# A change to a kernel

A Trainium2 kernel in raw Bass. Each change is traced through the code before it is run; then its result is given, and at the end why.

## The inputs

From the reference program:

~~~python
D_MODEL = 1024
BATCH = 1
SEQ = 1024
DEPTH = 1
MIX_WIDTH = D_MODEL
PLE_DIM = 256
DA_WIDTH = MIX_WIDTH // 2
DA_HEADS = 4
DA_V_DIM = DA_WIDTH // DA_HEADS
DA_HEAD_DIM = DA_V_DIM // 2
ROT_DIM = DA_HEAD_DIM // 4
ROPE_THETA = 500000.0
Q_BLOCK = 128
HG_WIDTH = MIX_WIDTH - DA_WIDTH
HG_HEADS = 4
HG_KEY_DIM = HG_WIDTH // HG_HEADS
HG_VAL_DIM = HG_WIDTH // HG_HEADS
CHUNK = 64
D_FF = 2816
CONV_WIDTH = 3
EPS = 1e-6
IN_SPLIT_SIZES = (
    DA_HEADS * 2 * DA_HEAD_DIM,
    DA_HEADS * 2 * DA_HEAD_DIM,
    DA_HEADS * DA_V_DIM,
    HG_HEADS * HG_KEY_DIM,
    HG_HEADS * HG_KEY_DIM,
    HG_HEADS * HG_KEY_DIM,
    HG_HEADS * HG_VAL_DIM,
    HG_HEADS * HG_VAL_DIM,
)
IN_COLS = sum(IN_SPLIT_SIZES)
IN_SPLIT_POINTS = tuple(int(c) for c in np.cumsum(IN_SPLIT_SIZES)[:-1])
HEAD_DIM = 64
CONV_HEADS = 4
ATTN_HEADS = 8
SGU_HEADS = 4
CONV_W = CONV_HEADS * HEAD_DIM
ATTN_W = ATTN_HEADS * HEAD_DIM
SGU_W = SGU_HEADS * HEAD_DIM
D_MIX = CONV_W + ATTN_W + SGU_W
def setup_inputs(seed=0):
    out = dict(first_inputs(seed))
    for name, value in second_inputs(seed + 1).items():
        if name != "x":
            out[name + "_2"] = value
    return out
def setup_inputs(seed=0):
    import zlib
    import numpy as np
    out = dict(_drawn_inputs(seed))
    spreads = {}
    factors = {'lam_q1': 64.0,
     'hg_lb_gamma': 3.104,
     'ffn_conv_b': 5.149,
     'norm_ple_g': 6.537,
     'q_norm_g_2': 5.144,
     'k_norm_g_2': 7.132,
     'sgu_norm_g_2': 6.376,
     'sgu_b_2': 4.696,
     'norm3_g_2': 36.358}
    for name, (base, spread) in spreads.items():
        noise = np.random.default_rng([zlib.crc32(name.encode()), seed]).standard_normal(out[name].shape)
        drawn = base * np.exp(spread * noise) if base else spread * noise
        out[name] = jnp.asarray(drawn.astype(out[name].dtype))
    for name, factor in factors.items():
        out[name] = (out[name] * factor).astype(out[name].dtype)
    return out
~~~

## The kernel

This version passes the check below. Parts that the changes do not touch are left out, as marked.

~~~python
import itertools
from contextlib import ExitStack
import numpy as np
import concourse.bass as bass
from concourse import mybir
F32 = mybir.dt.float32
F32R = mybir.dt.float32r
I32 = mybir.dt.int32
ALU = mybir.AluOpType
ACT = mybir.ActivationFunctionType
AX_X = mybir.AxisListType.X
P = 128
T = 1024
HALF = 512
KT = 8
FT = 22
FT2 = 32
PT = 2
# ... lines 19 to 22 left out
HEADS = 4
# ... lines 24 to 45 left out
U_DA = 0
U_HG = U_DA + 3 * HEADS
U_OUT = U_HG + 5 * HEADS
U_OUTH = U_OUT + KT
U_PLE = U_OUTH + KT
# ... lines 51 to 54 left out
U_SU = U_CV1 + 3
U_OUT2 = U_SU + 2
U_PLE2 = U_OUT2 + KT
# ... lines 58 to 71 left out
Q_MIX, Q_FFN, Q_PLE, Q_1, Q_2, Q_3 = range(0, 6 * KT, KT)
H_MIX, H_PLE, H_1, H_3 = range(0, 4 * KT, KT)
E_A22, E_S1, E_S3, E_A11, E_S2, E_A12, E_S4 = range(7)
B_OF = ("T4", "T1", "T3", "B11", "T2", "B21", "B22")
BANK = (0, 1, 2, 3, 4, 3, 4)
BANK_FIRST = (0, 4, 1, 6, 5, 6, 5)
PRE = 5
# ... lines 79 to 84 stand in the diff
        self.entry0, self.full0, self.pair0, self.group0 = entry0, full0, pair0, group0
        self.n_pairs = groups * pairs
        self.first_due, self.second_due = DUE[turn]
        self.full = 7 * self.n_pairs + 2 * KT * groups
        self.kinds = []
        for q in range(self.n_pairs):
# ... lines 91 to 100 left out
        self.before = [max([m for m in range(n) if self.slot[m] == self.slot[n]], default=None)
                       for n in range(self.entries)]
    def begins(self, q):
        return q % self.pairs == 0 and q > 0
    def place(self, e):
        return self.slot[e - self.entry0]
# ... lines 107 to 109 left out
    def entry(self, q, i):
        return self.entry0 + self.index["pair", q, i]
    def down_entry(self, g, c):
        return self.entry0 + self.index["down", g, c]
    def emb_entry(self, v, h):
        return self.entry0 + self.index["emb", v, h]
    def done(self, q, i):
        return self.full0 + 7 * q + i + 1 + 2 * KT * self.downs_before(q, i)
    def down_done(self, g, n):
        pairs = 7 * self.pairs * (g + 1) + (PRE if g + 1 < self.groups else 0)
        return self.full0 + pairs + 2 * KT * g + n + 1
# ... lines 121 to 124 left out
def first_loads(ff, q, g=None, c=None):
    before = 0 if ff is FF1 else FF1.n_pairs + 2 * FF1.groups
# ... lines 127 to 129 left out
    groups = 0 if q == 0 else (q - 1) // ff.pairs
    return before + q + 1 + 2 * groups
DUE = ((E_S3, E_A11), (E_A22, E_S1))
FF1 = Plan(0, G1, 2, 0, 0, 0, 0, (1, 3, 0, 2), (2, 3, 0, 1), 19)
FF2 = Plan(1, G2, 1, FF1.entries, FF1.full, FF1.n_pairs, G1, (0, 2, 1, 3), (0, 1, 2, 3), 13)
# ... lines 135 to 137 left out
def half_no(u, hf):
    return 2 * u + hf + 1
# ... lines 140 to 142 left out
def filling(u0, n, slots, nk=KT, first=0, end=None):
# ... lines 144 to 183 left out
def bass_two_blocks(nc, io):
    ctx = ExitStack()
    with ctx:
        def at(name, cols, off, dt=F32, parts=P):
            shape = [parts, *cols] if isinstance(cols, tuple) else [parts, cols]
            return nc.alloc_sbuf_tensor_at(name, shape, dt, offset=SBUF_BASE + off)
        def sem(name):
            return ctx.enter_context(nc.semaphore(name))
        KB = 1024
        a_hi = at("a_hi", (KT, T), 0, F32R)
# ... lines 194 to 198 left out
        w_raw = at("w_raw", (2, T), 160 * KB)
        w_hi = at("w_hi", (2, T), 168 * KB, F32R)
        w_lo = at("w_lo", (2, T), 176 * KB, F32R)
        rstd = at("rstd", T, 184 * KB)
        TMP = 188 * KB
        pad_a = at("pad_a", (2, 1032), TMP)
        sq = at("sq", (2, 1032), TMP)
        c_buf = at("c_buf", T, TMP + 8256)
        ss = at("ss", T, TMP + 8256 + 4096)
# ... lines 208 to 221 left out
        S0 = 64 * KB
        xpart = [at(f"part{k}", T, (16 + 4 * k if k < 4 else 32 + 4 * k) * KB) for k in range(KT)]
# ... lines 224 to 281 left out
        gv = at("gv", (2, T), S0 + 20 * KB)
        gu = at("gu", (2, T), TMP)
        gvt = at("gvt", (2, KT, P), S0 + 48 * KB)
# ... lines 285 to 293 stand in the diff
        fsq2 = at("fsq2", (2, T), S0 + 8 * KB)
        fss = at("fss", (2, T), S0 + 48 * KB)
        class Operands:
            def __init__(self, name, places, hidden):
                self.comb = [[at(f"{name}_comb{n}{j}", (4, HALF), pl[n] * KB, F32R) for n in range(2)]
                             for j, pl in enumerate(places)]
                self.stage = [at(f"{name}_stage{j}", (4, HALF), pl[1] * KB) for j, pl in enumerate(places)]
                self.lower = [[at(f"{name}_lower{n}{j}", T, pl[2 + n] * KB, F32R) for n in range(2)]
                              for j, pl in enumerate(places)]
                self.first = [[at(f"{name}_first{n}{j}", HALF, pl[4 + n] * KB, F32R) for n in range(2)]
                              for j, pl in enumerate(places)]
                self.hidden = [[at(f"{name}_hid{n}{t}", T, hidden[n][t] * KB, F32R) for t in range(NB)]
                               for n in range(2)]
            def block(self, name, j, low):
                if name == "B11":
                    return self.first[j][low][:, :]
                if name in ("B21", "B22"):
# ... lines 311 to 320 stand in the diff
        pad = at("pad", 1032, TMP)
        uv = at("uv", (2, HALF), TMP + 4128)
        uv_row = uv[:, :, :].rearrange("p a b -> p (a b)")
        conv = at("conv", T, TMP + 8256 + 4096)
        def ring(tile, r):
            return tile[:, r // 2, r % 2 * HALF:(r % 2 + 1) * HALF]
# ... lines 327 to 333 left out
        w_in = [sem(f"w_in{s}") for s in range(2)]
        w_hi_done = sem("w_hi_done")
        w_split = sem("w_split")
        acc_full = sem("acc_full")
        acc_free = sem("acc_free")
        x_in = [sem(f"x_in{k}") for k in range(KT)]
        x_out = sem("x_out")
        out_done = sem("out_done")
        h_hi = sem("h_hi")
        h_lo = sem("h_lo")
        sq_ready = sem("sq_ready")
        ss_ready = sem("ss_ready")
# ... lines 346 to 419 left out
        e_hi_done = sem("e_hi_done")
        e_lo = sem("e_lo")
        f_full = sem("f_full")
# ... lines 423 to 427 left out
        t_lo = sem("t_lo")
# ... lines 429 to 431 left out
        hid_ready = sem("hid_ready")
        hid_sq = sem("hid_sq")
        hid_hi = sem("hid_hi")
# ... lines 435 to 441 stand in the diff
        lam_ready = sem("lam_ready")
        g_ready = sem("g_ready")
        ho_mm = sem("ho_mm")
# ... lines 445 to 457 left out
        def _(sp_):
# ... lines 459 to 509 left out
            def weights(name, u0, n, cols=(T, T), first=0, skip=0):
                src = io[name]
                def load(i, s, u):
                    sp_.wait_ge(w_split, u - 1)
                    sp_.dma_start(w_raw[:, s, 0:cols[s]],
                                  src[bass.ds(2 * i + s + skip, 1), :, 0:cols[s]].rearrange("u p n -> (u p) n")
                                  ).then_inc(w_in[s], 16)
# ... lines 517 to 534 stand in the diff
                elif i == 0:
                    sp_.wait_ge(s_ready, 4 * (n - 1) + 3)
                elif i == 1:
                    sp_.wait_ge(s_ready, 4 * (n - 1) + 4)
                elif i == 2:
                    sp_.wait_ge(e_lo, ff.entry(q - 1, E_S3) + 1)
                else:
                    sp_.wait_ge(e_lo, ff.entry(q - 1, E_A22) + 1)
# ... lines 543 to 548 stand in the diff
                if c == 0 and ff.group0 + g:
                    sp_.wait_ge(e_lo, (ff.down_entry(g - 1, 2) if g else FF1.down_entry(G1 - 1, 2)) + 1)
                elif c == 1 and last and ff.begins(q):
                    sp_.wait_ge(e_lo, ff.down_entry(g - 1, 3) + 1)
                elif c == 1:
                    sp_.wait_ge(s_ready, 4 * (ff.pair0 + q) + 3)
                elif c >= 2:
                    sp_.wait_ge(e_lo, ff.down_entry(g, c - 2) + 1)
                src = io[name][g, :, c * HALF:(c + 1) * HALF]
                if c % 2:
                    sp_.dma_start(quarter[0], src).then_inc(quarter_in[0], 16)
                else:
                    sp_.dma_start(chunk[:, :], src).then_inc(chunk_in, 16)
            def load_emb(ff, name, v, h):
                if v:
                    sp_.wait_ge(e_lo, ff.emb_entry(0, h) + 1)
                elif h:
                    sp_.wait_ge(e_lo, ff.entry(ff.n_pairs - 1, E_A22) + 1)
                    sp_.wait_ge(s_ready, 4 * (ff.pair0 + ff.n_pairs - 1) + 1)
                else:
                    sp_.wait_ge(e_lo, ff.entry(ff.n_pairs - 1, E_S3) + 1)
# ... lines 570 to 579 stand in the diff
                    if ff.begins(q):
                        load_chunk(ff, second, g - 1, 0)
                    if q + 1 < ff.n_pairs:
                        load_quarter(ff, first, q + 1, 3)
                        load_quarter(ff, first, q + 1, 2)
# ... lines 585 to 598 stand in the diff
                    load_emb(ff, emb_name, 1, h)
                for u in range(u0, u0 + 2):
                    sp_.wait_ge(e_lo, (ff.emb_entry(1, 1) if u > u0 else ff.down_entry(ff.groups - 1, 3)) + 1)
                    sp_.dma_start(w_raw[:, u % 2, :], io[emb_name][NE + u - u0]).then_inc(w_in[u % 2], 16)
            feed_forward_weights(FF1, "w_gu", "w_dn", "p", "w_ple", U_PLE)
            weights("w_ple", U_PLE, KT, first=1, skip=NE)
# ... lines 605 to 610 left out
        def _(pool):
# ... lines 612 to 618 left out
            def split(u0, n, cols=(T, T)):
# ... lines 620 to 640 left out
                else:
                    with pool.Fori(0, n // 2, 1) as i:
                        for s in range(2):
                            one_unit(u0 + 2 * i + s, s, u0 // 2 + i, False)
            def sums_of_squares(q, k):
                pool.wait_ge(sq_ready, q + k + 1)
                if k:
                    pool.wait_ge(ss_ready, q + k)
# ... lines 649 to 675 stand in the diff
                        pool.wait_ge(quarter_in[i], 16 * (n + 2 * ff.turn + 1))
# ... lines 677 to 722 stand in the diff
            mm = nc.tensor.matmul
            def k_step(u, hf, k, s, hi, lo, nk, bank=None, free=None):
                bank = hf if bank is None else bank
                if k == 0 and hf == 0:
                    pe.wait_ge(w_split, u + 1)
                if k == 0 and free is not None:
                    pe.wait_ge(acc_free, free)
                elif k == 0 and bank == hf and not (isinstance(u, int) and half_no(u, hf) <= 2):
                    pe.wait_ge(acc_free, half_no(u, hf) - 2)
                cols = slice(hf * HALF, hf * HALF + HALF)
                wh, wl = w_hi[:, s, k * P:(k + 1) * P], w_lo[:, s, k * P:(k + 1) * P]
# ... lines 734 to 756 left out
            def gated_half(u, hf, k):
# ... lines 758 to 762 left out
                cols = slice(hf * HALF, hf * HALF + HALF)
                wh, wl = w_hi[:, u % 2, k * P:(k + 1) * P], w_lo[:, u % 2, k * P:(k + 1) * P]
# ... lines 765 to 798 left out
            def product_step(ff, of, q, i, j, bank, start, stop, done):
                r = ff.place(ff.entry(q, i))
                w = slice(j * P, (j + 1) * P)
                wh, wl = ring(w_hi, r)[:, w], ring(w_lo, r)[:, w]
                hi, lo = of.block(B_OF[i], j, 0), of.block(B_OF[i], j, 1)
                mm(ps[:, bank, :], wh, hi, start=start, stop=False, skip_group_check=True)
                mm(ps[:, bank, :], wh, lo, start=False, stop=False, skip_group_check=True)
                last = mm(ps[:, bank, :], wl, hi, start=False, stop=stop, skip_group_check=True)
                if done:
                    last.then_inc(f_full, 1)
# ... lines 809 to 823 left out
            def downward(ff, of, g):
                for c in range(4):
                    r = ff.place(ff.down_entry(g, c))
                    pe.wait_ge(e_lo, ff.down_entry(g, c) + 1)
                    for t in range(2):
                        for hf in range(2):
# ... lines 830 to 833 left out
                            cols = slice(hf * HALF, (hf + 1) * HALF)
                            for k in range(NB):
# ... lines 836 to 838 left out
                                wh, wl = ring(w_hi, r)[:, w], ring(w_lo, r)[:, w]
# ... lines 840 to 843 left out
                            last.then_inc(f_full, 1)
            def embed(ff, v):
                n = ff.pair0 + ff.n_pairs - 1
                for h in range(2):
                    r = ff.place(ff.emb_entry(v, h))
                    pe.wait_ge(e_lo, ff.emb_entry(v, h) + 1)
                    for t in range(2):
                        for hf in range(2):
# ... lines 852 to 854 left out
                            else:
                                pe.wait_ge(f_read, 7 * n + 5)
                            if e == KT:
# ... lines 858 to 883 stand in the diff
                product(ff, of, 0, 5)
                pe.wait_ge(acc_free, half_no(u_last, 1))
                st_bcast(n_stat, 1, 2)
                product(ff, of, 0, 6)
                for q in range(1, ff.n_pairs):
                    for i in range(7):
                        if i == PRE and ff.begins(q):
                            downward(ff, of, q // ff.pairs - 1)
                        product(ff, of, q, i)
                embed(ff, 0)
                downward(ff, of, ff.groups - 1)
                embed(ff, 1)
# ... lines 896 to 1257 left out
        def _(dve):
# ... lines 1259 to 1266 left out
            def col(name, j=0, n=1):
                return vec[:, bass.ds(VEC[name] + j, n)]
# ... lines 1269 to 1282 left out
            def prep(q, k, gain, xk, h):
                dve.wait_ge(h_hi, h + k + 1)
                stt(a_lo[:, k, :], xk, gain, a_hi[:, k, :].bitcast(F32), ALU.mult,
                    ALU.subtract).then_inc(h_lo, 1)
                dve.wait_ge(sq_ready, q + k + 1)
                if q + k:
                    dve.wait_ge(ss_ready, q + k)
                tt(ss[:, :], ss[:, :], sq[:, k % 2, 0:T], ALU.add).then_inc(ss_ready, 1)
# ... lines 1291 to 1396 left out
            def low(h, t, m):
                dve.wait_ge(qk_high, 4 * h + 2 * (1 - t) + m + 1)
                r, o = slice(64 * m, 64 * m + 64), slice(64 * (1 - m), 64 * (1 - m) + 64)
                hi = (dkk if t else dqs)[h % 2][m][r, :].bitcast(F32)
                ins = tt(dkl[h % 2][r, :] if t else dqs[h % 2][m][o, :], dq[h % 2][r, t, :], hi, ALU.subtract)
                if m:
                    ins.then_inc(qk_low, 1)
# ... lines 1404 to 1470 left out
            for h in range(HEADS):
# ... lines 1472 to 1482 left out
                def decay_pairs(l):
                    src, first = decays(l)
# ... lines 1485 to 1517 left out
                def decay(l, g):
                    hs, n = 1 << l, HALF >> (l + 1)
                    src, first = decays(l)
# ... lines 1521 to 1590 left out
            def staged(of, jj, gain):
# ... lines 1592 to 1599 left out
                stt(t4, b[:, 0:HALF], g4, t2, ALU.mult, ALU.subtract).then_inc(t_stage, 1)
            def lows(of, which, jj, gain):
                k, k4 = jj, jj + KPAIR
                t0 = 3 * (KPAIR * which + jj)
                dve.wait_ge(t_hi, t0 + 1)
                stt(of.first[jj][1][:, :], x[:, k, 0:HALF], col(gain, k), of.first[jj][0][:, :].bitcast(F32),
                    ALU.mult, ALU.subtract).then_inc(t_lo, 1)
                dve.wait_ge(t_hi, t0 + 2)
                stt(of.lower[jj][1][:, :], x[:, k4, :], col(gain, k4), of.lower[jj][0][:, :].bitcast(F32),
                    ALU.mult, ALU.subtract).then_inc(t_lo, 1)
# ... lines 1610 to 1615 stand in the diff
                    step(stt(x[:, k, :], x[:, k, :], col("final", k), rstd[:, :], ALU.mult, ALU.mult))
                nc.vector.memset(ss[:, :], 0.0).then_inc(ss_zero, 1)
                dve.wait_ge(xf_ready, 2)
# ... lines 1619 to 1626 stand in the diff
                    elif n in (1, 3):
                        staged(of, n // 2, gain)
                    elif n == 5:
                        dve.wait_ge(b_free, 1)
                        staged(of, 2, gain)
# ... lines 1632 to 1637 stand in the diff
                dve.wait_ge(f_full, ff.down_done(g, n))
                tt(x[:, u, c], ps[:, 5 + (2 * KT * (ff.group0 + g) + n) % 3, :], x[:, u, c],
                   ALU.add).then_inc(x_add, 1)
            def last_down(ff, h, gain):
                g = ff.groups - 1
                def low(k):
                    dve.wait_ge(h_hi, h + k + 1)
                    stt(a_lo[:, k, :], x[:, k, :], col(gain, k), a_hi[:, k, :].bitcast(F32), ALU.mult,
                        ALU.subtract).then_inc(h_lo, 1)
                dve.wait_ge(hid_lo, NB * (ff.group0 + g) + NB)
                nc.vector.memset(ss[:, :], 0.0).then_inc(ss_zero, 1)
# ... lines 1649 to 1672 left out
            def hidden_low(of, n, k, src):
                dve.wait_ge(hid_hi, n + 1)
                tt(of.hidden[1][k][:, :], src, of.hidden[0][k][:, :].bitcast(F32), ALU.subtract).then_inc(hid_lo, 1)
# ... lines 1676 to 1681 left out
            nc.vector.memset(ss[:, :], 0.0).then_inc(ss_zero, 1)
            for n in range(KT):
                k = KORD[n]
                dve.wait_ge(acc_free, half_no(U_OUT + n, 1))
                add_to_x(U_OUTH + n, k, xpart[n], 2 * (n % 2))
                dve.wait_ge(acc_free, half_no(U_OUTH + n, 1))
                if n % 2:
                    staged(of1, n // 2, "norm_ffn")
# ... lines 1690 to 1695 stand in the diff
            def gated_tile(q):
                n = 7 * q
                bk = BANK if q else BANK_FIRST
                gate = pad[:, 1:T + 1]
                some = adds(FF1, q)
# ... lines 1701 to 1791 left out
            def weights(p, n, hh):
                _, _, w, masked = SEGS[n]
                s = NSEG * p + n
                a = sa[:, 2 * (s % 2) + hh, 0:w]
                dve.wait_ge(sa_done, 2 * s + hh + 1)
                if masked:
                    step(tt(a[:, w - P:w], a[:, w - P:w], ctri[:, :], ALU.mult))
                dve.wait_ge(scanned, 2 * s + hh + 1)
                if s >= 2:
                    dve.wait_ge(sw_tr, 2 * (s - 2) + hh + 1)
                top = T if masked else T - SEGS[n - 1][2]
                tt(sw[:, 2 * (s % 2) + hh, 0:w], a, srem[:, hh, top - w + 1:top + 1],
                   ALU.mult).then_inc(sw_ready, 1)
# ... lines 1805 to 1906 left out
        def _(act):
            def av(out, in_, f, **kw):
                return nc.scalar.activation(out, in_, f, **kw)
# ... lines 1910 to 1917 left out
            def col(name, j=0, n=1):
                return vec[:, VEC[name] + j:VEC[name] + j + n]
            def dcol(name, j=0, n=1):
                return der[:, DER[name] + j:DER[name] + j + n]
            def prep(q, k, gain, xk):
                av(a_hi[:, k, :], xk, ACT.Copy, scale=gain).then_inc(h_hi, 1)
                if q + k >= 2:
                    act.wait_ge(ss_ready, q + k - 1)
                av(sq[:, k % 2, 0:T], xk, ACT.Square).then_inc(sq_ready, 1)
# ... lines 1927 to 2041 left out
            for h in range(HEADS):
# ... lines 2043 to 2077 left out
                act.wait_ge(acc_free, half_no(u + 4, 1))
                av(hg[:, :], hg[:, :], ACT.Silu).then_inc(silu_done, 1)
                act.wait_ge(ho_mm, h + 1)
                av(mix[:, HEADS + h, :], banks(6), ACT.Copy).then_inc(ho_out, 1)
                act.wait_ge(ho_out, h + 1)
                av(hkd_flat, mix[:, HEADS + h, :], ACT.Square).then_inc(o_sq, 1)
            st_sqrt(N_HG + HEADS - 1, 8)
            def rounded(first, last, m):
                act.wait_ge(mix_ready, m)
                for k in range(first, last):
                    av(b_hi[:, k, :], mix[:, k, :], ACT.Copy).then_inc(f_hi, 1)
            def load_x(source):
# ... lines 2090 to 2098 stand in the diff
                    act.wait_ge(ss_ready, q + n - 1)
                av(sq[:, n % 2, 0:T], x[:, KORD[n], :], ACT.Square).then_inc(sq_ready, 1)
            def highs(of, jj, gain):
                av(of.first[jj][0][:, :], x[:, jj, 0:HALF], ACT.Copy, scale=col(gain, jj)).then_inc(t_hi, 1)
                av(of.lower[jj][0][:, :], x[:, jj + KPAIR, :], ACT.Copy, scale=col(gain, jj + KPAIR)).then_inc(t_hi, 1)
            def output_weights_high(u, cols):
                act.wait_ge(w_split, u)
                act.wait_ge(w_in[u % 2], 16 * (u // 2 + 1))
                act.wait_ge(acc_full, half_no(u - 2, 1))
                av(w_hi[:, u % 2, 0:cols], w_raw[:, u % 2, 0:cols], ACT.Copy).then_inc(w_hi_done, 1)
# ... lines 2109 to 2118 stand in the diff
                av(emb[k][:, hf * HALF:(hf + 1) * HALF], ps[:, 2 * (e // KT) + e % 3, :], ACT.Copy).then_inc(e_out, 1)
            def entry_high(ff, e):
                if e >= ff.entry0 + ff.entries:
# ... lines 2122 to 2124 left out
                if before is not None:
                    held, a, b = ff.kinds[before]
                    if held == "pair":
                        act.wait_ge(f_full, ff.done(a, b))
                    elif held == "down":
                        act.wait_ge(f_full, ff.down_done(a, 4 * b + 3))
# ... lines 2131 to 2133 left out
                if kind == "emb":
                    act.wait_ge(quarter_in[2 + i], 16 * ff.emb_loads(q))
                    src = quarter[2 + i]
                elif kind == "down" and i % 2:
                    act.wait_ge(quarter_in[0], 16 * first_loads(ff, None, q, i))
                    src = quarter[0]
                elif kind == "down":
                    act.wait_ge(chunk_in, 16 * (2 * (ff.group0 + q) + i // 2 + 1))
                    src = chunk[:, :]
                elif i == E_A11:
                    act.wait_ge(quarter_in[0], 16 * first_loads(ff, q))
                    src = quarter[0]
                elif i == E_A12:
                    act.wait_ge(quarter_in[1], 16 * (n + 1))
                    src = quarter[1]
                elif i == E_A22:
                    act.wait_ge(quarter_in[3], 16 * (n + 2 * ff.turn + 1))
                    src = quarter[3]
                elif i == E_S3:
                    act.wait_ge(s_ready, 4 * n + 2)
                    src = quarter[2]
                else:
                    act.wait_ge(s_ready, 4 * n + {E_S1: 1, E_S2: 3, E_S4: 4}[i])
                    src = asum[:, :]
# ... lines 2158 to 2174 left out
            def squared_high(q, k):
                n = FF1.n_pairs + NB * q + k
                src = uv_row if k else pad[:, 0:T]
                act.wait_ge(hid_ready, n + 1)
                av(src, src, ACT.Square).then_inc(hid_sq, 1)
                act.wait_ge(hid_sq, NB * q + k + 1)
                av(of2.hidden[0][k][:, :], src, ACT.Copy).then_inc(hid_hi, 1)
            def feed_forward(ff, first_part, second_part, n_stat):
                for q in range(ff.n_pairs):
                    for i in range(7):
                        if i == PRE and ff.begins(q):
                            for c in range(4):
                                entry_high(ff, ff.down_entry(q // ff.pairs - 1, c) + 4)
                        if q and i == ff.first_due:
                            first_part(q - 1)
                        if q and i == ff.second_due:
# ... lines 2191 to 2198 stand in the diff
                        if q == 0 and i == E_A12:
                            keep_rstd(n_stat + 1, 2)
            def last_down(ff, q, gain, u0):
                e = ff.down_entry(ff.groups - 1, 0)
# ... lines 2203 to 2214 stand in the diff
                av(w_hi[:, 1, :], w_raw[:, 1, :], ACT.Copy).then_inc(w_hi_done, 1)
            output_weights_high(U_OUTH, HALF)
            mix_high(KT - 1, mg_hi[3][:, :])
            output_weights_high(U_OUTH + 1, HALF)
# ... lines 2219 to 2239 stand in the diff
            leave_embedding(0, 1)
            gelu(n_last)
            leave_embedding(0, 2)
            leave_embedding(0, 3)
            entry_high(FF1, FF1.down_entry(G1 - 1, 2))
# ... lines 2245 to 2383 left out
            entry_high(FF2, FF2.entry0 + 1)
            highs(of2, 2, "norm2")
            combined_high(of2, 1, 2)
            act.wait_ge(acc_full, half_no(U_OUT2 + KT - 1, 1))
            entry_high(FF2, FF2.entry0 + 2)
# ... lines 2389 to 2397 stand in the diff
            leave_embedding(1, 0)
            leave_embedding(1, 1)
            squared_high(n_last, 1)
            for n in range(2, KT):
                leave_embedding(1, n)
# ... lines 2403 to 2432 left out
def kernel(**inputs):
# ... lines 2434 to 2440 left out
    def cols(a, n):
# ... lines 2442 to 2449 left out
    vecs = {
# ... lines 2451 to 2454 left out
        "qn": cols(np.tile(v["q_norm_g_2"][0], 2), 1), "kn": cols(np.tile(v["k_norm_g_2"][0], 2), 1),
# ... lines 2456 to 2469 left out
    arrays["w_mix"] = tiles(v["w_in"][0], order)
    kord = list(KORD)
    arrays["w_out"] = np.concatenate([tiles(v["w_out"][0][:HALF], kord), tiles(v["w_out"][0][HALF:], kord)], 0)
# ... lines 2473 to 2494 left out
    io = {k: nc.dram_tensor(f"in_{k}", a.shape, mybir.dt.from_np(a.dtype), kind="ExternalInput").ap()
          for k, a in arrays.items()}
    io["out"] = nc.dram_tensor("out_x", (P, KT, T), F32, kind="ExternalOutput").ap()
# ... lines 2498 to 2501 left out
~~~

## The check

Each version is built for the chip and then run in the instruction-level simulator with its race detector on. The run must end, and the outputs must be finite and agree with the reference within bounds. A version can fail by a data race, a semaphore race, a deadlock, NaN or inf, wrong values, a read of memory that it has not written, or a refusal by the build. The simulator fills memory that was never written with NaN and refuses most reads of bytes that still belong to an earlier tile.

## Change 1, to the kernel above

~~~diff
--- before.py
+++ after.py
@@ -79,6 +79,7 @@
 COMB = {"T4": 0, "T1": 1, "T3": 2, "T2": 3}
 KORD = (0, 4, 1, 5, 2, 6, 3, 7)
 KPAIR = KT // 2
+SQ_POOL = (4, 6)
 class Plan:
     def __init__(self, turn, groups, pairs, entry0, full0, pair0, group0, order, late_order, switch):
         self.turn, self.groups, self.pairs = turn, groups, pairs
@@ -285,9 +286,9 @@
         gw = at("gw", (4, P), S0 + 32 * KB)
         gb = at("gb", (2, P), S0 + 34 * KB)
         gmask = at("gmask", P, S0 + 35 * KB)
-        p_raw = at("p_raw", (PT, T), S0 + 32 * KB)
+        p_raw = [at(f"p_raw{k}", T, S0 + o * KB) for k, o in enumerate((32, 56))]
         e_hi = at("e_hi", (PT, T), S0 + 40 * KB, F32R)
-        e_lo_ = at("e_lo_", (PT, T), S0 + 32 * KB, F32R)
+        e_lo_ = [at(f"e_lo_{k}", T, S0 + o * KB, F32R) for k, o in enumerate((32, 56))]
         emb = [at(f"emb{k}", T, S0 + 4 * k * KB) for k in range(KT)]
         fsq = at("fsq", (2, T), S0 + 40 * KB)
         rstd_f = at("rstd_f", T, S0 + 60 * KB)
@@ -311,10 +312,10 @@
                     c = HALF * (name == "B22")
                     return self.lower[j][low][:, c:c + HALF]
                 return self.comb[j][low][:, COMB[name], :]
-        of1 = Operands("fa", ((0, 8, 32, 36, 40, 42), (16, 24, 76, 44, 84, 86), (48, 104, 120, 92, 124, 126),
+        of1 = Operands("fa", ((0, 8, 32, 36, 40, 42), (120, 24, 76, 44, 84, 86), (48, 104, 16, 92, 20, 22),
                               (56, 96, 64, 68, 72, 74)), ((88, 80), (112, 116)))
-        of2 = Operands("fb", ((0, 8, 16, 20, 24, 26), (28, 36, 44, 48, 52, 54), (56, 64, 72, 76, 96, 98),
-                              (104, 120, 80, 84, 100, 102)), ((88, 92), (112, 116)))
+        of2 = Operands("fb", ((0, 8, 16, 20, 24, 26), (28, 36, 44, 48, 52, 54), (56, 96, 72, 76, 64, 66),
+                              (104, 120, 80, 84, 68, 70)), ((88, 92), (112, 116)))
         quarter = [w_raw[:, i // 2, i % 2 * HALF:(i % 2 + 1) * HALF] for i in range(4)]
         chunk = at("chunk", HALF, TMP + 8256 + 2048)
         asum = at("asum", HALF, TMP + 8256)
@@ -435,7 +436,7 @@
         hid_lo = sem("hid_lo")
         f_hi = sem("f_hi")
         f_lo = sem("f_lo")
-        p_in = sem("p_in")
+        p_in = [sem(f"p_in{k}") for k in range(PT)]
         p_hi = sem("p_hi")
         p_lo = sem("p_lo")
         pg_sig = sem("pg_sig")
@@ -517,18 +518,11 @@
                 with sp_.Fori(first, n // 2, 1) as i:
                     for s in range(2):
                         load(i, s, u0 + 2 * i + s)
-            weights("w_mix", U_DA, U_OUT, first=(3 * HEADS + 4) // 2)
-            for k in range(2 * KT):
-                u = U_OUT + k
-                sp_.wait_ge(w_split, u - 1)
-                sp_.dma_start(w_raw[:, u % 2, 0:HALF], io["w_out"][k]).then_inc(w_in[u % 2], 16)
-                if k == 1:
-                    sp_.wait_ge(acc_full, half_no(U_OUT - 1, 1))
-                    for j in range(KT):
-                        sp_.dma_start(xpart[j][:, :], io["x"][:, KORD[j], :]).then_inc(x_in[j], 16)
             def load_quarter(ff, name, q, i):
                 n = ff.pair0 + q
-                if q == 0:
+                if q == 0 and i % 2 and ff.turn == 0:
+                    sp_.wait_ge(w_split, U_OUT)
+                elif q == 0:
                     sp_.wait_ge(w_split, (U_PLE, U_PLE2)[ff.turn] - 1 + i // 2)
                 elif i == 0 and ff.begins(q - 1):
                     sp_.wait_ge(e_lo, ff.down_entry((q - 1) // ff.pairs - 1, 3) + 1)
@@ -543,6 +537,17 @@
                     sp_.wait_ge(s_ready, 4 * (n - 1) + 1)
                 sp_.dma_start(quarter[i], io[name][2 * q + i // 2, :, i % 2 * HALF:(i % 2 + 1) * HALF]
                               ).then_inc(quarter_in[i], 16)
+            weights("w_mix", U_DA, U_OUT, first=(3 * HEADS + 4) // 2)
+            for k in range(2 * KT):
+                u = U_OUT + k
+                sp_.wait_ge(w_split, u - 1)
+                sp_.dma_start(w_raw[:, u % 2, 0:HALF], io["w_out"][k]).then_inc(w_in[u % 2], 16)
+                if k == 1:
+                    sp_.wait_ge(acc_full, half_no(U_OUT - 1, 1))
+                    for j in range(KT):
+                        sp_.dma_start(xpart[j][:, :], io["x"][:, KORD[j], :]).then_inc(x_in[j], 16)
+                    load_quarter(FF1, "w_gu", 0, 3)
+                    load_quarter(FF1, "w_gu", 0, 1)
             def load_chunk(ff, name, g, c):
                 last = g + 1 == ff.groups
                 q = ff.n_pairs - 1 if last else ff.pairs * (g + 1)
@@ -570,10 +575,10 @@
                 sp_.dma_start(quarter[2 + h], io[name][v, :, h * HALF:(h + 1) * HALF]
                               ).then_inc(quarter_in[2 + h], 16)
             def load_p(ff, name, k):
-                sp_.wait_ge(f_full, ff.done(ff.n_pairs - 1, 3 + k))
-                sp_.dma_start(p_raw[:, k, :], io[name][:, k, :]).then_inc(p_in, 16)
+                sp_.wait_ge(f_full, ff.done(ff.n_pairs - 1, E_S1))
+                sp_.dma_start(p_raw[k][:, :], io[name][:, k, :]).then_inc(p_in[k], 16)
             def feed_forward_weights(ff, first, second, p_name, emb_name, u0):
-                for i in range(4):
+                for i in (range(0, 4) if ff.turn else (0, 2)):
                     load_quarter(ff, first, 0, i)
                 for q in range(ff.n_pairs):
                     g = q // ff.pairs
@@ -585,14 +590,14 @@
                     else:
                         load_emb(ff, emb_name, 0, 1)
                         load_emb(ff, emb_name, 0, 0)
+                        load_p(ff, p_name, 0)
+                        load_p(ff, p_name, 1)
                     if ff.begins(q):
                         for c in range(1, 4):
                             load_chunk(ff, second, g - 1, c)
                     if q + 1 < ff.n_pairs:
                         load_quarter(ff, first, q + 1, 0)
                         load_quarter(ff, first, q + 1, 1)
-                load_p(ff, p_name, 0)
-                load_p(ff, p_name, 1)
                 for c in range(4):
                     load_chunk(ff, second, ff.groups - 1, c)
                 for h in range(2):
@@ -649,27 +654,33 @@
                 else:
                     pool.wait_ge(ss_zero, {Q_FFN: 1, Q_PLE: 2, Q_2: 3, Q_3: 4}[q])
                 nc.gpsimd.tensor_tensor(ss[:, :], ss[:, :], sq[:, k % 2, 0:T], ALU.add).then_inc(ss_ready, 1)
-            def lows_and_sums(u0, cols, q):
+            def lows_and_sums(ff, u0, cols, q):
                 for u in range(u0, u0 + KT):
                     s = u % 2
                     pool.wait_ge(w_hi_done, u + 1)
                     nc.gpsimd.tensor_tensor(w_lo[:, s, 0:cols], w_raw[:, s, 0:cols],
                                             w_hi[:, s, 0:cols].bitcast(F32), ALU.subtract).then_inc(w_split, 1)
-                    if u >= u0 + 2:
+                    if ff.turn == 0 and u == u0 + 4:
+                        low(ff, ff.entry(0, E_A22), quarter[3])
+                    if u0 + 2 <= u < u0 + 2 + SQ_POOL[ff.turn]:
                         sums_of_squares(q, u - u0 - 2)
-            def feed_forward(ff, q0, q1, u0):
+            def low(ff, e, src):
+                r = ff.place(e)
+                pool.wait_ge(e_hi_done, e + 1)
+                nc.gpsimd.tensor_tensor(ring(w_lo, r), src, ring(w_hi, r).bitcast(F32),
+                                        ALU.subtract).then_inc(e_lo, 1)
+            def feed_forward(ff, q1, u0):
                 tt = nc.gpsimd.tensor_tensor
-                def low(e, src):
-                    r = ff.place(e)
-                    pool.wait_ge(e_hi_done, e + 1)
-                    tt(ring(w_lo, r), src, ring(w_hi, r).bitcast(F32), ALU.subtract).then_inc(e_lo, 1)
                 def unit_low(u):
                     pool.wait_ge(w_hi_done, u + 1)
                     tt(w_lo[:, u % 2, :], w_raw[:, u % 2, :], w_hi[:, u % 2, :].bitcast(F32),
                        ALU.subtract).then_inc(w_split, 1)
+                def embedding_low(k):
+                    pool.wait_ge(p_hi, 2 * ff.turn + k + 1)
+                    tt(e_lo_[k][:, :], p_raw[k][:, :], e_hi[:, k, :].bitcast(F32), ALU.subtract).then_inc(p_lo, 1)
                 def chunk_lows(g):
                     for c in range(4):
-                        low(ff.down_entry(g, c), quarter[0] if c % 2 else chunk[:, :])
+                        low(ff, ff.down_entry(g, c), quarter[0] if c % 2 else chunk[:, :])
                 for q in range(ff.n_pairs):
                     n = ff.pair0 + q
                     for i in (3, 2):
@@ -677,46 +688,42 @@
                     if n:
                         pool.wait_ge(e_lo, (ff.entry(q - 1, E_S4) if q else FF1.entry(FF1.n_pairs - 1, E_S4)) + 1)
                     tt(asum[:, :], quarter[2], quarter[3], ALU.add).then_inc(s_ready, 1)
-                    low(ff.entry(q, E_A22), quarter[3])
+                    if q or ff.turn:
+                        low(ff, ff.entry(q, E_A22), quarter[3])
                     pool.wait_ge(quarter_in[0], 16 * first_loads(ff, q))
                     pool.wait_ge(s_ready, 4 * n + 1)
                     tt(quarter[2], quarter[0], quarter[2], ALU.subtract).then_inc(s_ready, 1)
-                    low(ff.entry(q, E_S1), asum[:, :])
-                    if q == 0:
-                        sums_of_squares(q0, KT - 2)
-                    low(ff.entry(q, E_S3), quarter[2])
-                    low(ff.entry(q, E_A11), quarter[0])
+                    low(ff, ff.entry(q, E_S1), asum[:, :])
+                    low(ff, ff.entry(q, E_S3), quarter[2])
+                    low(ff, ff.entry(q, E_A11), quarter[0])
                     pool.wait_ge(e_lo, ff.entry(q, E_S1) + 1)
                     tt(asum[:, :], asum[:, :], quarter[0], ALU.subtract).then_inc(s_ready, 1)
-                    if q == 0:
-                        sums_of_squares(q0, KT - 1)
-                    low(ff.entry(q, E_S2), asum[:, :])
+                    low(ff, ff.entry(q, E_S2), asum[:, :])
                     if ff.begins(q):
                         chunk_lows(q // ff.pairs - 1)
-                    low(ff.entry(q, E_A12), quarter[1])
+                    low(ff, ff.entry(q, E_A12), quarter[1])
                     pool.wait_ge(e_lo, ff.entry(q, E_S2) + 1)
                     tt(asum[:, :], quarter[1], asum[:, :], ALU.subtract).then_inc(s_ready, 1)
-                    low(ff.entry(q, E_S4), asum[:, :])
-                low(ff.emb_entry(0, 0), quarter[2])
-                low(ff.emb_entry(0, 1), quarter[3])
-                for k in range(PT):
-                    pool.wait_ge(p_hi, 2 * ff.turn + k + 1)
-                    tt(e_lo_[:, k, :], p_raw[:, k, :], e_hi[:, k, :].bitcast(F32), ALU.subtract).then_inc(p_lo, 1)
+                    low(ff, ff.entry(q, E_S4), asum[:, :])
+                low(ff, ff.emb_entry(0, 0), quarter[2])
+                embedding_low(0)
+                low(ff, ff.emb_entry(0, 1), quarter[3])
+                embedding_low(1)
                 chunk_lows(ff.groups - 1)
                 for k in range(KT):
                     if k in (0, 2):
-                        low(ff.emb_entry(1, k // 2), quarter[2 + k // 2])
+                        low(ff, ff.emb_entry(1, k // 2), quarter[2 + k // 2])
                     if k == 6:
                         unit_low(u0)
                     sums_of_squares(q1, k)
                 unit_low(u0 + 1)
             split(U_DA, 6)
             split(U_OUT, KT, (HALF, HALF))
-            lows_and_sums(U_OUTH, HALF, Q_FFN)
-            feed_forward(FF1, Q_FFN, Q_PLE, U_PLE)
+            lows_and_sums(FF1, U_OUTH, HALF, Q_FFN)
+            feed_forward(FF1, Q_PLE, U_PLE)
             split(U_PLE + 2, U_OUT2 - U_PLE - 2)
-            lows_and_sums(U_OUT2, T, Q_2)
-            feed_forward(FF2, Q_2, Q_3, U_PLE2)
+            lows_and_sums(FF2, U_OUT2, T, Q_2)
+            feed_forward(FF2, Q_3, U_PLE2)
             split(U_PLE2 + 2, KT - 2)
         @block.tensor
         def _(pe):
@@ -858,26 +865,30 @@
                                 pe.wait_ge(f_read, 7 * n + 7)
                             c = slice(hf * HALF, (hf + 1) * HALF)
                             out = ps[:, 2 * v + e % 3, :]
+                            w = [slice((PT * t + k) * P, (PT * t + k + 1) * P) for k in range(PT)]
+                            for k in range(PT):
+                                if e == 0:
+                                    pe.wait_ge(p_hi, 2 * ff.turn + k + 1)
+                                mm(out, ring(w_lo, r)[:, w[k]], e_hi[:, k, c], start=(k == 0), stop=False)
+                                mm(out, ring(w_hi, r)[:, w[k]], e_hi[:, k, c], start=False, stop=False)
                             for k in range(PT):
                                 if e == 0:
                                     pe.wait_ge(p_lo, 2 * ff.turn + k + 1)
-                                w = slice((PT * t + k) * P, (PT * t + k + 1) * P)
-                                wh, wl = ring(w_hi, r)[:, w], ring(w_lo, r)[:, w]
-                                mm(out, wh, e_hi[:, k, c], start=(k == 0), stop=False)
-                                mm(out, wh, e_lo_[:, k, c], start=False, stop=False)
-                                last = mm(out, wl, e_hi[:, k, c], start=False, stop=(k == PT - 1))
+                                last = mm(out, ring(w_hi, r)[:, w[k]], e_lo_[k][:, c], start=False,
+                                          stop=(k == PT - 1))
                             last.then_inc(e_mm, 1)
             def feed_forward(ff, of, u_last, n_stat, ss_count):
                 t0 = 3 * KPAIR * ff.turn
-                for j in range(KPAIR):
-                    for i in range(4):
-                        if j == 0:
-                            pe.wait_ge(e_lo, ff.entry(0, i) + 1)
-                            if i in (0, 2):
-                                pe.wait_ge(acc_free, half_no(u_last - 1, i // 2))
+                for i in range(4):
+                    pe.wait_ge(e_lo, ff.entry(0, i) + 1)
+                    if i in (0, 2):
+                        pe.wait_ge(acc_free, half_no(u_last - 1, i // 2))
+                    for j in range(KPAIR - 1):
                         pe.wait_ge(t_lo, t0 + 3 * j + 3)
-                        product_step(ff, of, 0, i, j, BANK_FIRST[i], j == 0, j == KPAIR - 1 and i != 3,
-                                     j == KPAIR - 1)
+                        product_step(ff, of, 0, i, j, BANK_FIRST[i], j == 0, False, False)
+                pe.wait_ge(t_lo, t0 + 3 * KPAIR)
+                for i in range(4):
+                    product_step(ff, of, 0, i, KPAIR - 1, BANK_FIRST[i], False, i != 3, True)
                 product(ff, of, 0, 4)
                 pe.wait_ge(ss_ready, ss_count)
                 st_sums(ss, one, 1)
@@ -1610,6 +1621,11 @@
                 dve.wait_ge(t_hi, t0 + 3)
                 tt(of.comb[jj][1][:, :, :], of.stage[jj][:, :, :], of.comb[jj][0][:, :, :].bitcast(F32),
                    ALU.subtract).then_inc(t_lo, 1)
+            def late_sums(turn, q):
+                for n in range(SQ_POOL[turn], KT):
+                    dve.wait_ge(sq_ready, q + n + 1)
+                    dve.wait_ge(ss_ready, q + n)
+                    tt(ss[:, :], ss[:, :], sq[:, n % 2, 0:T], ALU.add).then_inc(ss_ready, 1)
             def out_projection(u0, turn, of, gain):
                 def scaled(k):
                     dve.wait_ge(x_in[k], 16 * turn)
@@ -1619,8 +1635,11 @@
                 scaled(KORD[0])
                 for n in range(KT):
                     add_to_x(u0 + n, KORD[n], bank=2 if n in (1, KT - 1) else 0)
-                    if n + 1 < KT:
+                    if n < 5:
                         scaled(KORD[n + 1])
+                    elif n == 5:
+                        scaled(KORD[6])
+                        scaled(KORD[7])
                     dve.wait_ge(acc_free, half_no(u0 + n, 1))
                     if n in (2, 4):
                         lows(of, 1, n // 2 - 1, gain)
@@ -1632,6 +1651,7 @@
                         lows(of, 1, 2, gain)
                 staged(of, 3, gain)
                 lows(of, 1, 3, gain)
+                late_sums(1, Q_2)
             def add_down(ff, g, n):
                 u, hf = n // 2, n % 2
                 c = slice(hf * HALF, (hf + 1) * HALF)
@@ -1690,6 +1710,7 @@
                 elif n:
                     lows(of1, 0, n // 2 - 1, "norm_ffn")
             lows(of1, 0, KPAIR - 1, "norm_ffn")
+            late_sums(0, Q_FFN)
             st_inverse(N_FFN, 8, 1.0 / T)
             for at_ in (0, T + 1):
                 step(nc.vector.memset(pad[:, at_:at_ + 1], 0.0))
@@ -2090,9 +2111,13 @@
                 for k in range(KT):
                     act.wait_ge(f_lo, F_MIX2 + k + 1)
                     act.dma_start(x[:, k, :], source[:, k, :]).then_inc(x_in[k], 16)
-            def prep_due(ff, q, gain, k):
+            def prep_due(ff, q, gain, k, between=None):
                 act.wait_ge(x_add, 2 * KT * (ff.group0 + ff.groups - 1) + 2 * k + 2)
-                prep(q, k, col(gain, k), x[:, k, :])
+                av(a_hi[:, k, :], x[:, k, :], ACT.Copy, scale=col(gain, k)).then_inc(h_hi, 1)
+                if between:
+                    between()
+                act.wait_ge(ss_ready, q + k - 1)
+                av(sq[:, k % 2, 0:T], x[:, k, :], ACT.Square).then_inc(sq_ready, 1)
             def square_of(q, n, u):
                 act.wait_ge(acc_free, half_no(u, 1))
                 if n >= 2:
@@ -2109,10 +2134,9 @@
             def combined_high(of, which, jj):
                 act.wait_ge(t_stage, KPAIR * which + jj + 1)
                 av(of.comb[jj][0][:, :, :], of.stage[jj][:, :, :], ACT.Copy).then_inc(t_hi, 1)
-            def round_embedding(turn):
-                for k in range(PT):
-                    act.wait_ge(p_in, 16 * (2 * turn + k + 1))
-                    av(e_hi[:, k, :], p_raw[:, k, :], ACT.Copy).then_inc(p_hi, 1)
+            def round_embedding(turn, k):
+                act.wait_ge(p_in[k], 16 * (turn + 1))
+                av(e_hi[:, k, :], p_raw[k][:, :], ACT.Copy).then_inc(p_hi, 1)
             def leave_embedding(turn, e):
                 k, hf = e // 2, e % 2
                 act.wait_ge(e_mm, 2 * KT * turn + e + 1)
@@ -2191,8 +2215,8 @@
                             second_part(q - 1)
                         if i == (E_S2 if q else E_S1):
                             copy_first(ff, q)
-                        if q + 1 == ff.n_pairs and i == E_S4:
-                            round_embedding(ff.turn)
+                        if q + 1 == ff.n_pairs and i in (E_S2, E_A12):
+                            round_embedding(ff.turn, i - E_S2)
                         entry_high(ff, ff.entry(q, i) + 4)
                         if q == 0 and i == E_S2:
                             st_sqrt(n_stat, 8)
@@ -2203,12 +2227,12 @@
                 for k in range(KT):
                     if k in (1, 3):
                         entry_high(ff, e + 4 + k // 2)
-                    if k == KT - 1:
-                        act.wait_ge(w_in[0], 16 * (u0 // 2 + 1))
-                        act.wait_ge(f_full, ff.down_done(ff.groups - 1, 2 * KT - 1))
-                        av(w_hi[:, 0, :], w_raw[:, 0, :], ACT.Copy).then_inc(w_hi_done, 1)
-                    prep_due(ff, q, gain, k)
-                for n in range(KT, 2 * KT):
+                    prep_due(ff, q, gain, k, (lambda: leave_embedding(ff.turn, KT)) if k == KT - 1 else None)
+                leave_embedding(ff.turn, KT + 1)
+                act.wait_ge(w_in[0], 16 * (u0 // 2 + 1))
+                act.wait_ge(f_full, ff.down_done(ff.groups - 1, 2 * KT - 1))
+                av(w_hi[:, 0, :], w_raw[:, 0, :], ACT.Copy).then_inc(w_hi_done, 1)
+                for n in range(KT + 2, 2 * KT):
                     leave_embedding(ff.turn, n)
                 act.wait_ge(w_in[1], 16 * (u0 // 2 + 1))
                 act.wait_ge(e_mm, ff.emb_done(1, 1))
@@ -2219,21 +2243,20 @@
             for n in range(KT):
                 if n + 2 < KT:
                     output_weights_high(U_OUTH + n + 2, HALF)
-                if n % 2 == 0:
+                act.wait_ge(acc_free, half_no(U_OUTH + n, 1))
+                if n % 2:
+                    highs(of1, n // 2, "norm_ffn")
+                elif n:
+                    combined_high(of1, 0, n // 2 - 1)
+                if n < SQ_POOL[0]:
                     square_of(Q_FFN, n, U_OUTH + n)
-                    if n:
-                        combined_high(of1, 0, n // 2 - 1)
-                else:
-                    act.wait_ge(acc_free, half_no(U_OUTH + n, 1))
-                    highs(of1, n // 2, "norm_ffn")
-                    if n == KT - 1:
-                        entry_high(FF1, 2)
-                        entry_high(FF1, 3)
-                        combined_high(of1, 0, KPAIR - 1)
-                    square_of(Q_FFN, n, U_OUTH + n)
-                if n == KT - 2:
-                    entry_high(FF1, 0)
-                    entry_high(FF1, 1)
+                if n in (2, 6):
+                    entry_high(FF1, n // 4)
+            entry_high(FF1, 2)
+            entry_high(FF1, 3)
+            combined_high(of1, 0, KPAIR - 1)
+            for n in range(SQ_POOL[0], KT):
+                square_of(Q_FFN, n, U_OUTH + n)
             feed_forward(FF1, gelu, gated_high, N_FFN)
             n_last = FF1.n_pairs - 1
             leave_embedding(0, 0)
@@ -2389,9 +2412,9 @@
             entry_high(FF2, FF2.entry0 + 3)
             act.wait_ge(acc_free, half_no(U_OUT2 + KT - 1, 1))
             highs(of2, 3, "norm2")
-            square_of(Q_2, KT - 2, U_OUT2 + KT - 2)
             combined_high(of2, 1, 3)
-            square_of(Q_2, KT - 1, U_OUT2 + KT - 1)
+            for n in range(SQ_POOL[1], KT):
+                square_of(Q_2, n, U_OUT2 + n)
             n_last = FF2.n_pairs - 1
             feed_forward(FF2, lambda q: squared_high(q, 0), lambda q: squared_high(q, 1), N_2)
             squared_high(n_last, 0)
~~~

### Trace

1. Hunks in order.
- `SQ_POOL = (4, 6)`: new constant.
- `p_raw`, `e_lo_`: lists at S0+32 and S0+56 KB (96–100, 120–124 KB); tile 1 was at 100–104.
- `of1`, `of2`: places permuted.
- `p_in`: one semaphore per k.
- SP: `w_mix`/`w_out` loads move below `load_quarter`; FF1 quarters 3 and 1 load at `k == 1` behind `w_split >= U_OUT`.
- `load_p`: waits `ff.done(n_pairs-1, E_S1)`, issued after the first `load_emb` pair; FF1 loop loads quarters (0, 2) only.
- Pool: `low` hoisted, E_A22 low moved into `lows_and_sums`, sums capped by `SQ_POOL`, `embedding_low` interleaved.
- PE: `embed` reordered with `p_hi` waits; first pair loops i outside j.
- DVE: `late_sums`; `scaled(KORD[7])` one trip earlier.
- ACT: `prep_due`, `round_embedding(turn, k)`, `last_down`, output loop, FF2 squares reordered.

2. Places. `comb` and `stage` take 8 KB, `lower` 4 KB, `first` 2 KB.
- of1[1]: comb0 120–128, comb1 24–32. of1[2]: comb0 48–56, comb1 104–112, lower 16–20 and 92–96, first 20–24. of1[3]: comb1 96–104. No overlap.
- of2[2]: comb1 96–104, first 64–68. of2[3]: first 68–72, comb0 104–112, comb1 120–128. No overlap.
- `xpart[0]` is 16–20, `xpart[1]` 20–24. `highs(of1, 2)` writes 16–22 at n=5 behind `acc_free >= half_no(U_OUTH+5, 1)`, after DVE's `add_to_x` for n=0, 1. Ordered.
- `combined_high(of1, 0, 1)` writes 120–128 at n=4. The earlier owner of those bytes is in lines left out.

3. Does `load_p` overwrite operands PE still needs? `p_raw[0]` lies in a comb1 at 96–104: columns T4 (96–98), T1 (98–100). `p_raw[1]` at 120–124 is T4, T1 of of1[1] comb0 or of2[3] comb1. By `B_OF`, products 0 and 1 read T4 and T1. `done(q, E_S1)` is the `f_full` count after product 1 of the last pair, so both are finished. T3, T2 sit in the untouched upper 4 KB.

4. `e_hi` at 104–112: k=0 covers T4, T1; k=1 covers T3 (108–110), T2 (110–112), read by product 4 (E_S2). `round_embedding(turn, 1)` runs at i = E_A12 = 5. The trip before calls `entry_high(ff, ff.entry(q, 4) + 4)`, which waits `f_full >= ff.done(a, b)` for the previous holder of its ring slot. With four slots in rotation that holder is entry (q, 4), covering product 4; the slot table is left out. In FF1 the old call at i=6 had two such waits ahead; the new one has the single wait it needs.

5. Early quarters. `quarter[1]`, `quarter[3]` are `w_raw[:, 0/1, HALF:T]`; `w_out` loads and splits use `0:HALF`. `w_split >= U_OUT` (32) means units 0..31 are split, the last full-width readers. Each `quarter_in[i]` still gets one increment for q=0, so `first_loads` and `16*(n+1)` hold.

6. Early E_A22. FF1's order (1, 3, 0, 2) puts entry 0 in slot 1, `w_hi[:, 0, HALF:T]`, and entry 1 in slot 3; both are free halves. ACT calls `entry_high(FF1, 0)` at n=2 (`2//4 = 0`), after `output_weights_high(U_OUTH+4)`. Pool splits u0+4, then waits `e_hi_done >= 1`. ACT before that needs `acc_free` for U_OUTH+2 and `square_of(n=2)` needing `ss_ready >= q+1`, given by Pool at u0+2. No cycle.
`entry_high(FF1, 1)` at n=6 needs `s_ready >= 1`: Pool finishes u0+7 first, whose high ACT issued at n=5, and needs quarter 2, loaded after `w_split >= U_PLE`. That arrives with the last split. The skipped low for q=0 keeps `e_lo` order 1, 2, 3, 4.

7. Sums, turn 0. Pool adds k=0..3 at u0+2..u0+5. ACT squares n=4..7 after the loop; n=4 waits `ss_ready >= q+3`, n=6 waits q+5. DVE `late_sums` n=4 waits `sq_ready >= q+5`, `ss_ready >= q+4`. DVE reaches it after `lows(of1, 0, 3)`, needing `combined_high(of1, 0, 3)`, issued before the squares. Each `ss_ready` increment waits on its predecessor, so the Pool-to-DVE handover is ordered; the total stays q+8. Turn 1: Pool k=0..5, DVE 6, 7; same chain.

8. Does a later use of the `sq` bytes collide? `sq` slot 0 is `pad`, slot 1 is `uv`. The `pad` memsets follow `late_sums` and `st_inverse`, which depends on PE's `ss_ready` wait. `asum` at TMP+8256 and `ss` at TMP+12352 are disjoint from `sq`.

9. PE first pair. Product 0 needs `e_lo >= 1` and `t_lo` up to t0+9; product 3 needs `e_lo` entry 3, from `entry_high(FF1, 3)`, issued before `combined_high(3)`. For FF2, `t_lo` t0+9 comes from `lows(of, 1, 2)`, before `staged(of, 3)`. Bank 6 (i=3) is started behind the waits of i=0, 2. The four `f_full` increments keep order 0..3. DVE's bank-releasing adds do not wait on these products.

10. `scaled(KORD[7])` early. It waits `x_in[7]` and writes `x[:, 7]` in place; its consumer `add_to_x` for n=7 is further away than before. `step` and `load_x`'s caller are partly left out.

11. `embed`. `e_lo_[k]` aliases `p_raw[k]`; Pool writes it after `p_hi`, when ACT's read is complete. PE waits `p_hi` before `e_hi`, `p_lo` before `e_lo_`. Six matmuls, one `start`, one `stop`: same sum. Pool's `embedding_low(0)` follows the low of emb(0,0); ACT's rounds precede its waits on later products. `p_in[k]` gets 16 per turn, matching `16*(turn+1)`. SP's `load_p` precedes only chunk loads, which product 1 of the last pair does not need when `begins(q)` is handled: `load_chunk(g-1, 1..3)` feed `downward` at PRE=5, after product 1.

12. `last_down`. `prep_due` now always waits `ss_ready >= q+k-1`; q = 16 or 40, already at least 2, so unchanged. At k=7 `leave_embedding(turn, KT)` waits `e_mm`: `embed(ff, 1)` follows `downward`, complete since `x_add` reached its last value, and needs emb(1,0) low, which Pool issues at k=0. `emb[4]` at 80–84 KB is `of1.hidden[1][0]`, read by `downward` only, already finished; for of2 it is `lower[3][0]`, long dead. With v=1 the banks are 2+e%3; the release waits are partly left out. Pool's `unit_low(u0)` at k=6 now waits for a high issued after square 7. Square 7 waits `ss_ready >= q+6`, meaning sums k=0..5, all issued before `unit_low`. The high needs `w_in[0]`, loaded after the low of `down_entry(G-1, 3)`, and `leave_embedding(KT+1)`, whose matmul e=9 uses emb(1,0). Does slot 0's overwrite harm `embed(1)`? The old code wrote it under the same two waits, and `w_hi[:, 1]` waits `emb_done(1, 1)`, consistent with emb(1,*) in slots 2, 3; the table is left out. Sums 6, 7 then proceed.

13. Weighing. No certain fault appears; counts and cycles close. The riskiest new access is `round_embedding(turn, 1)` writing T2's bytes, closed by `act.wait_ge(f_full, ff.done(a, b))` in the preceding `entry_high`, given a rotating slot table. Next is of1[1] comb0 at 120–128 against an unseen owner. A pass is forecast, with a data race the likeliest alternative.

Verdict before the run: it passes the check (chance of passing: 62 in 100).

### Result

The version passed the check. It also gave the right result on a Trainium2 chip.

## Why change 1 passed

A near version failed with a semaphore race:

~~~text
SemaphoreRace: Activation (I-23975) waits for semaphore $217 p_in >= 16, which can be met by SP (I-694) (incremented it to 16) and also by SP (I-696) (incremented it to 32): on hardware the wait may pass after either.
~~~

From that version to this one:

~~~diff
--- before.py
+++ after.py
@@ -437,5 +437,5 @@
         f_hi = sem("f_hi")
         f_lo = sem("f_lo")
-        p_in = sem("p_in")
+        p_in = [sem(f"p_in{k}") for k in range(PT)]
         p_hi = sem("p_hi")
         p_lo = sem("p_lo")
@@ -577,5 +577,5 @@
             def load_p(ff, name, k):
                 sp_.wait_ge(f_full, ff.done(ff.n_pairs - 1, E_S1))
-                sp_.dma_start(p_raw[k][:, :], io[name][:, k, :]).then_inc(p_in, 16)
+                sp_.dma_start(p_raw[k][:, :], io[name][:, k, :]).then_inc(p_in[k], 16)
             def feed_forward_weights(ff, first, second, p_name, emb_name, u0):
                 for i in (range(0, 4) if ff.turn else (0, 2)):
@@ -2136,5 +2136,5 @@
                 av(of.comb[jj][0][:, :, :], of.stage[jj][:, :, :], ACT.Copy).then_inc(t_hi, 1)
             def round_embedding(turn, k):
-                act.wait_ge(p_in, 16 * (2 * turn + k + 1))
+                act.wait_ge(p_in[k], 16 * (turn + 1))
                 av(e_hi[:, k, :], p_raw[k][:, :], ACT.Copy).then_inc(p_hi, 1)
             def leave_embedding(turn, e):
~~~

The tightest place was ACT's wait for the loads of `load_p`. In the earlier kernel the two loads waited on different counts, `ff.done(ff.n_pairs - 1, 3 + k)`. The change gives both the same wait, `ff.done(ff.n_pairs - 1, E_S1)`, so the two DMAs are issued back to back; it also moves the rounding of `p_raw[0]` from i = E_S4 up to i = E_S2, where both can still be in flight.

The near version kept one semaphore: both loads did `.then_inc(p_in, 16)`, and `round_embedding` waited for `16 * (2 * turn + k + 1)`, which is 16 for turn 0, k = 0. The message reports that wait: `p_in >= 16` can be met by I-694 or by I-696, likely the loads of `p_raw[0]` and `p_raw[1]`.

The Trainium skill, page "DMA: Bandwidth & Descriptors", states the same rule: DMA completion is not first-in-first-out per issuing engine, and two transfers in flight on one semaphore can fill each other's count, so each in-flight buffer needs its own semaphore. Message and page agree. On a chip ACT could copy a partly landed `p_raw[0]` (not run).

The passing version closes this with `p_in = [sem(f"p_in{k}") for k in range(PT)]`. Each `p_in[k]` gets one load per turn, so `act.wait_ge(p_in[k], 16 * (turn + 1))` is met by that tile's load alone: 16, then 32.

The trace in hindsight. Step 11 came closest: it counted 16 per turn on `p_in[k]`, but never noted that both loads can be in flight at ACT's wait for the first, which is what makes a wait for the first load alone unsafe on a shared semaphore.

Step 12 is false in "`emb[4]` at 80–84 KB is `of1.hidden[1][0]`": with `((88, 80), (112, 116))` the tile at 80 KB is `of1.hidden[0][1]`, and `hidden[1][0]` is at 112. The conclusion does not change. Step 11 is false in "SP's `load_p` precedes only chunk loads": the second pair of `load_emb` calls and the loads of units `u0` and `u0 + 1` follow it too, but product 1 needs none of them.

Steps 2, 4, 10 and 12 rested on left-out lines (earlier owner of 120–128, slot table, `step`, bank waits); the race detector's pass settles them for the simulated run.

To carry over. When a change lets two loads be in flight together at a reader's wait, check that each destination has its own completion semaphore, with a reader's count that only that load can reach, or that the reader waits for the full count of both loads.
